# A change to a kernel

A Trainium2 kernel in raw Bass. Each change is traced through the code before it is run; then its result is given, and at the end why.

## The inputs

From the reference program:

~~~python
D_MODEL = 1024
BATCH = 1
SEQ = 256
DEPTH = 2
DEC_BATCH = 8
DEC_SEQ = 1
PAST_LEN = 2048
PAGE_SIZE = 128
POOL_WIDTH = D_MODEL // 2
LRU_WIDTH = D_MODEL - POOL_WIDTH
MIX_WIDTH = POOL_WIDTH + LRU_WIDTH
IN_WIDTH = POOL_WIDTH + 2 * LRU_WIDTH
POOL_WINDOWS = (2, 4, 8, 16)
N_POOL_GROUPS = len(POOL_WINDOWS)
POOL_GROUP_DIM = POOL_WIDTH // N_POOL_GROUPS
POOL_BUF = max(POOL_WINDOWS) - 1
N_LRU_HEADS = 8
LRU_HEAD_DIM = LRU_WIDTH // N_LRU_HEADS
CONV_WIDTH = 4
LRU_C = 8.0
D_FF = 128 * int(round(8 * D_MODEL / 3 / 128))
N_MOD = 9
ALPHA = (2 * DEPTH) ** 0.25
BETA = (8 * DEPTH) ** -0.25
LN_EPS = 1e-5
kernel_name = "hybrid_pool_rglru_macaron_deepnorm_step"
_drawn_inputs = setup_inputs
def setup_inputs(seed: int = 0) -> dict:
    key = jax.random.key(seed)
    ks = jax.random.split(key, 32)
    f32 = jnp.float32
    n = lambda k, s, sc: jax.random.normal(k, s, f32) * sc
    u = jax.random.uniform(ks[20], (DEPTH, LRU_WIDTH), f32, 0.9, 0.999)
    s = u ** (1.0 / LRU_C)
    lam = jnp.log(s) - jnp.log1p(-s)
    return {
        "x_prompt": n(ks[0], (BATCH, SEQ, D_MODEL), 1.0),
        "x_sample": n(ks[1], (DEC_BATCH, DEC_SEQ, D_MODEL), 1.0),
        "state_pool": n(ks[2], (DEPTH, DEC_BATCH, POOL_BUF, POOL_WIDTH), 1.0),
        "state_conv": n(ks[3], (DEPTH, DEC_BATCH, CONV_WIDTH - 1, LRU_WIDTH), 1.0),
        "state_rglru": n(ks[4], (DEPTH, DEC_BATCH, LRU_WIDTH), 0.5),
        "c_prompt": n(ks[5], (BATCH, D_MODEL), 1.0),
        "c_sample": n(ks[6], (DEC_BATCH, D_MODEL), 1.0),
        "w_ada": n(ks[7], (DEPTH, D_MODEL, N_MOD * D_MODEL), 0.1 * D_MODEL ** -0.5),
        "b_ada": n(ks[8], (DEPTH, N_MOD * D_MODEL), 0.01),
        "ffn1_wgu": n(ks[9], (DEPTH, D_MODEL, 2 * D_FF), D_MODEL ** -0.5),
        "ffn1_wdown": n(ks[10], (DEPTH, D_FF, D_MODEL), BETA * D_FF ** -0.5),
        "w_in": n(ks[11], (DEPTH, D_MODEL, IN_WIDTH), D_MODEL ** -0.5),
        "w_out": n(ks[12], (DEPTH, MIX_WIDTH, D_MODEL), BETA * MIX_WIDTH ** -0.5),
        "w_pool": n(ks[13], (DEPTH, N_POOL_GROUPS, POOL_GROUP_DIM, POOL_GROUP_DIM), POOL_GROUP_DIM ** -0.5),
        "pool_scale": 1.0 + n(ks[14], (DEPTH, POOL_WIDTH), 0.1),
        "conv_w": n(ks[15], (DEPTH, CONV_WIDTH, LRU_WIDTH), CONV_WIDTH ** -0.5),
        "conv_b": n(ks[16], (DEPTH, LRU_WIDTH), 0.01),
        "w_rg_a": n(ks[17], (DEPTH, N_LRU_HEADS, LRU_HEAD_DIM, LRU_HEAD_DIM), LRU_HEAD_DIM ** -0.5),
        "b_rg_a": n(ks[18], (DEPTH, LRU_WIDTH), 0.01),
        "w_rg_x": n(ks[19], (DEPTH, N_LRU_HEADS, LRU_HEAD_DIM, LRU_HEAD_DIM), LRU_HEAD_DIM ** -0.5),
        "b_rg_x": n(ks[21], (DEPTH, LRU_WIDTH), 0.01),
        "lru_lambda": lam,
        "ffn2_wgu": n(ks[22], (DEPTH, D_MODEL, 2 * D_FF), D_MODEL ** -0.5),
        "ffn2_wdown": n(ks[23], (DEPTH, D_FF, D_MODEL), BETA * D_FF ** -0.5),
        "ln_g": 1.0 + n(ks[24], (DEPTH, 3, D_MODEL), 0.02),
        "ln_b": n(ks[25], (DEPTH, 3, D_MODEL), 0.02),
    }
def setup_inputs(seed=0):
    import zlib
    import numpy as np
    out = dict(_drawn_inputs(seed))
    spreads = {}
    factors = {'b_rg_a': 26.194, 'b_rg_x': 8.0}
    for name, (base, spread) in spreads.items():
        noise = np.random.default_rng([zlib.crc32(name.encode()), seed]).standard_normal(out[name].shape)
        drawn = base * np.exp(spread * noise) if base else spread * noise
        out[name] = __import__('jax').numpy.asarray(drawn.astype(out[name].dtype))
    for name, factor in factors.items():
        out[name] = (out[name] * factor).astype(out[name].dtype)
    return out
~~~

## The kernel

This version passes the check below. Parts that the changes do not touch are left out, as marked.

~~~python
from contextlib import ExitStack
import concourse.bass as bass
from concourse import mybir
from concourse.alu_op_type import AluOpType as ALU
ACT = mybir.ActivationFunctionType
F32 = mybir.dt.float32
F32R = mybir.dt.float32r
AX_X = mybir.AxisListType.X
P = 128
SLOTS = 3
ADA_SLOTS = 4
WINDOWS = (2, 4, 8, 16)
VECTOR_STEPS = 174
class Own:
    def __init__(self, eng, sem):
        self.eng, self.sem, self.base, self.n = eng, sem, 0, 0
    def did(self, ins):
        ins.then_inc(self.sem, 1)
        self.n += 1
    def wait(self):
        self.eng.wait_ge(self.sem, self.base + self.n)
    def then(self, ins):
        self.did(ins)
        self.wait()
def trunk(nc: bass.Bass, x_prompt, x_sample, state_pool, state_conv, state_rglru, c_prompt, c_sample,
          w_ada, b_ada, ffn1_wgu, ffn1_wdown, w_in, w_out, w_pool, pool_scale, conv_w, conv_b,
          w_rg_a, b_rg_a, w_rg_x, b_rg_x, lru_lambda, ffn2_wgu, ffn2_wdown, ln_g, ln_b,
          y_prompt, y_sample, pool_prompt, conv_prompt, h_prompt, pool_sample, conv_sample, h_sample):
    DEPTH, D, _ = w_in.shape
    TP = x_prompt.shape[1]
    B = x_sample.shape[0]
    T = TP + B
    DT = D // P
    FT = ffn1_wdown.shape[1] // P
    WT = pool_scale.shape[1] // P
    BUF = state_pool.shape[2]
    CW = conv_w.shape[1]
    NMOD = w_ada.shape[2] // D
    HD = w_rg_a.shape[2]
    C = 1 + B
    ALPHA = (2 * DEPTH) ** 0.25
    EPS = 1e-5 / ALPHA ** 2
    LRU_C = 8.0
    assert (TP, DT, FT, WT, CW, HD, BUF) == (256, 8, 21, 4, 4, 64, 15)
    UP_UNITS, DOWN_UNITS, IN_UNITS, OUT_UNITS = FT, 12, 6, 6
    UNITS = 2 * (UP_UNITS + DOWN_UNITS) + IN_UNITS + OUT_UNITS
    UP = (0, UP_UNITS + DOWN_UNITS + IN_UNITS + OUT_UNITS)
    DOWN = (UP[0] + UP_UNITS, UP[1] + UP_UNITS)
    IN = DOWN[0] + DOWN_UNITS
    OUT = IN + IN_UNITS
    ROUNDS = UNITS // SLOTS
    assert UNITS % SLOTS == 0
    OUT_PLAN = [(0, 2, 0), (2, 3, 0), (5, 3, 0), (5, 3, 1), (2, 3, 1), (0, 2, 1)]
    S1, SC1, G1, S2, SC2, G2, S3, SC3, G3 = range(NMOD)
    CHUNKS = 4
    HALVES = 2
    PIECES = 4
    N_PARAM = 17
    with ExitStack() as ctx:
        def sb(name, shape, dt=F32, c=ctx):
            return c.enter_context(nc.sbuf_tensor(name, shape, dt))
        def sem(name):
            return ctx.enter_context(nc.semaphore(name))
# ... lines 64 to 78 left out
            ul = sb("ul", [P, WT, CW - 1 + T], c=c2)
            xc = sb("xc", [P, WT, T], c=c2)
            rg = sb("rg", [P, WT, T], c=c2)
            ig = sb("ig", [P, WT, T], c=c2)
# ... lines 83 to 99 left out
        last_ln = sb("last_ln", [P, 2, DT])
        spare = sb("spare", [P, 1])
        mod = sb("mod", [P, NMOD, DT, C])
# ... lines 103 to 112 left out
        pT = sb("pT", [P, NMOD * DT + 6 * DT])
# ... lines 114 to 118 left out
        small = sb("small", [P, WT, B])
        h0 = sb("h0", [P, WT, B])
        wp = sb("wp", [P, WT, P])
        wg = sb("wg", [P, 2, WT, P])
        bank = [ctx.enter_context(nc.psum_tensor(f"bank{i}", [P, 512], F32)) for i in range(8)]
        ADA_PART = (6, 7)
        ADA_OUT = [(6, 6)] * NMOD
        ADA_OUT[S1], ADA_OUT[SC1] = (3, 3), (6, 5)
        MEAN, VAR = 4, 5
        GATE_BANKS = (4, 5, 0, 1, 2, 3, 0, 1)
        bias_mod = pT[:, 0:NMOD * DT].rearrange("p (v m) -> p v m", v=NMOD)
        ln_gT = pT[:, NMOD * DT:NMOD * DT + 3 * DT].rearrange("p (v m) -> p v m", v=3)
        ln_bT = pT[:, NMOD * DT + 3 * DT:NMOD * DT + 6 * DT].rearrange("p (v m) -> p v m", v=3)
        pscT, cbT, baT, bxT, lamT = (qT[:, WT * i:WT * (i + 1)] for i in (0, 5, 6, 7, 8))
        cwT = qT[:, WT:5 * WT].rearrange("p (k m) -> p k m", k=CW)
        c8, nc8 = sp[:, 0], sp[:, 1]
        x_landed = sem("x_landed")
        c_landed = sem("c_landed")
        param_landed = sem("param_landed")
# ... lines 138 to 157 left out
        half_out = sem("half_out")
        mod_read = sem("mod_read")
# ... lines 160 to 175 left out
        xc_ready = sem("xc_ready")
# ... lines 177 to 198 left out
        vector_steps = sem("vector_steps")
# ... lines 200 to 207 left out
        def _(sync):
            with sync.Fori(0, DEPTH) as l:
                def slot_free(unit):
                    sync.wait_ge(lo_split, l * UNITS + unit + 1)
                def load_unit(unit, slot, halves):
                    slot_free(unit)
                    for dst, src in halves:
                        sync.dma_start(dst, src).then_inc(w_landed[slot], 16)
                def tiles(slot, c):
                    return raw[:, slot].rearrange("p (k c) -> p k c", c=c)
                def load_gate_up(f, tile, unit, slot):
                    half = raw[:, slot].rearrange("p (h k c) -> p h k c", h=2, c=P)
                    load_unit(unit, slot, [(half[:, h], gu_view[f][l, h, tile]) for h in range(2)])
                def load_down(f, pair, third, unit):
                    dst, src = tiles(third, 2 * P), down_view[f][l, third, pair]
                    load_unit(unit, third, [(dst[:, 0:4], src[:, 0:4]), (dst[:, 4:7], src[:, 4:7])])
                def load_ada(v, chunks=range(CHUNKS)):
                    for c in chunks:
                        sync.wait_ge(ada_used, l * (NMOD * CHUNKS) + (v * CHUNKS + c + 1))
                        sync.dma_start(ada_raw[:, c], ada_view[l, v, c // 2, c % 2]).then_inc(ada_landed[c], 16)
                def load_gate_ups(f, first, end=UP_UNITS // SLOTS):
                    with sync.Fori(first, end) as r:
                        for j in range(SLOTS):
                            load_gate_up(f, r * SLOTS + j, r * SLOTS + (UP[f] + j), j)
                def load_downs(f, first=0, end=DOWN_UNITS // SLOTS):
                    with sync.Fori(first, end) as pair:
                        for third in range(3):
                            load_down(f, pair, third, pair * SLOTS + (DOWN[f] + third))
                load_ada(S1)
                load_gate_up(0, 0, 0, 0)
                load_ada(SC1)
                load_gate_up(0, 1, 1, 1)
                load_gate_up(0, 2, 2, 2)
                load_gate_ups(0, 1, 4)
                load_ada(G1)
                load_gate_ups(0, 4)
                load_downs(0, 0, 2)
                load_ada(S2)
                load_downs(0, 2)
                load_ada(SC2)
                for i in range(IN_UNITS):
                    if i == 3:
                        load_ada(G2)
                    dst = tiles(i % SLOTS, 2 * P)
                    load_unit(IN + i, i % SLOTS, [(dst[:, 4 * k:4 * k + 4], in_view[l, i, :, 4 * k:4 * k + 4])
# ... lines 253 to 276 left out
        def _(pool):
# ... lines 278 to 280 left out
            pool.memset(eps[:], EPS).then_inc(consts, 1)
            pool.memset(wg[:], 0.0).then_inc(consts, 1)
            for g, w in enumerate(WINDOWS):
                pool.memset(inv_head[:, g, w - 1:16], 1.0 / w).then_inc(consts, 1)
# ... lines 285 to 294 left out
            with pool.Fori(0, DEPTH) as l:
                def load(dst, src):
                    pool.dma_start(dst, src).then_inc(param_landed, 16)
                lw = lambda a: a[l].rearrange("(r c) -> r c", c=P)
                nb, nl = NMOD * DT, 3 * DT
# ... lines 300 to 335 left out
        def _(pe):
            def transpose_rows(out, rows):
                return pe.transpose(out, rows, ident[0:rows.shape[0], 0:rows.shape[0]])
# ... lines 339 to 353 left out
            def layer(l):
                def unit_ready(unit):
                    pe.wait_ge(lo_split, l * UNITS + unit + (1 + SLOTS))
                def product(out, hi, lo, r_hi, r_lo, start, stop, done=None):
                    pe.matmul(out, hi, r_hi, start=start, stop=False)
                    pe.matmul(out, hi, r_lo, start=False, stop=False)
                    mm = pe.matmul(out, lo, r_hi, start=False, stop=stop)
                    if stop and done is not None:
                        mm.then_inc(done, 1)
                    return mm
                def weight(slot, i):
                    return w_hi[:, slot, i * P:(i + 1) * P], w_lo[:, slot, i * P:(i + 1) * P]
                def ada_part(v, h):
                    if h == 0 and v != SC1:
                        pe.wait_ge(mod_read, l * NMOD + (v + 1))
                    pe.wait_ge(part_ready, l * (NMOD * HALVES) + (v * HALVES + h + 1))
                    for k in range(DT):
                        c = 2 * h + k // 4
                        if k % 4 == 0:
                            pe.wait_ge(ada_landed[c], (l * NMOD + (v + 1)) * 16)
                        for g in range(4):
                            mm = pe.matmul(bank[ADA_PART[h]][32 * g:32 * g + 32, 0:P], cT[:, k, :],
                                           ada_raw[:, c, k % 4, g * P:(g + 1) * P], start=k == 0, stop=k == DT - 1,
                                           tile_position=(0, 32 * g))
                        if k % 4 == 3:
                            mm.then_inc(ada_used, 1)
                def ada_turn(v, h):
                    pe.wait_ge(part_ready, l * (NMOD * HALVES) + (v * HALVES + h + 3))
                    mm = pe.transpose(bank[ADA_OUT[v][h]][:, (h + 1) * P:(h + 2) * P], part[:, h], ident[:])
                    if h:
                        mm.then_inc(mod_out, 1)
                    elif v == SC1:
                        mm.then_inc(half_out, 1)
                def ada_rest(v):
                    ada_part(v, 1)
                    ada_turn(v, 0)
                    ada_turn(v, 1)
                def ada(v):
                    ada_part(v, 0)
                    ada_rest(v)
                def mean(i):
                    pe.wait_ge(sums_ready, l * 3 + (i + 1))
                    pe.matmul(bank[MEAN][:, 0:T], mean_w[:], zsum[:], start=True, stop=True).then_inc(stat_out, 1)
                def variance(i):
                    for m in range(DT):
                        if m % 2 == 0:
                            pe.wait_ge(squared, l * (3 * DT // 2) + (i * DT // 2 + m // 2 + 1))
                        mm = pe.matmul(bank[VAR][:, 0:T], mean_w[:], sq[:, m], start=m == 0, stop=m == DT - 1)
                    mm.then_inc(stat_out, 1)
                def turn_rows():
                    for b, src, a, n in ((2, up, TP, BUF + B), (3, ul, TP, CW - 1 + B), (4, hs, TP - 1, 1 + B)):
                        for m in range(WT):
                            t = pe.transpose(bank[b][0:n, m * P:(m + 1) * P], src[:, m, a:a + n], ident[:])
                        t.then_inc(rows_out, 1)
                def norm_beside(i, v, after):
                    ada_part(v, 0)
                    mean(i)
                    ada_rest(v)
                    variance(i)
                    ada_part(after, 0)
                    if i == 1:
                        turn_rows()
                    ada_part(after, 1)
                def keep_warm(n):
                    for _ in range(n):
                        pe.matmul(bank[ADA_PART[1]][:, 0:P], ident[:], ident[:], start=True, stop=True)
                def inputs_ready(first, k):
                    pe.wait_ge(m_ready, l * (3 * DT + 2) + (first + k + 1))
# ... lines 422 to 437 left out
                def feed_forward(f, vectors):
                    with pe.Fori(0, UP_UNITS // SLOTS) as r:
                        for j in range(SLOTS):
                            if j == 0 and f == 0:
                                pe.wait_ge(prep_read, l * 2 + 2)
                            if j == 1 and f == 1:
                                pe.wait_ge(rows_ready, l * 3 + 3)
                            unit_ready(r * SLOTS + (UP[f] + j))
                            turn = l * (2 * FT) + r * SLOTS + (f * FT + j + 1)
                            pe.wait_ge(gate_read, turn)
                            if j == 0:
                                pe.wait_ge(up_read, turn)
                                for k in range(DT):
                                    inputs_ready(f * (2 * DT + 2), k)
                                    product(bank[2 * j][:, 0:T], *weight(j, k), m_hi[:, k], m_lo[:, k],
                                            k == 0, k == DT - 1, gate_done)
                                    product(bank[2 * j + 1][:, 0:T], *weight(j, DT + k), m_hi[:, k], m_lo[:, k],
                                            k == 0, k == DT - 1, units_done)
                                continue
                            for k in range(DT):
                                product(bank[2 * j][:, 0:T], *weight(j, k), m_hi[:, k], m_lo[:, k],
                                        k == 0, k == DT - 1, gate_done)
                            pe.wait_ge(up_read, turn)
                            for k in range(DT):
                                product(bank[2 * j + 1][:, 0:T], *weight(j, DT + k), m_hi[:, k], m_lo[:, k],
                                        k == 0, k == DT - 1, units_done)
                    if f == 0:
                        ada_part(vectors[0], 0)
                        ada_part(vectors[0], 1)
                    for pair in range(4):
                        down_pair(f, pair, vectors[0])
                        if pair == 1 and len(vectors) > 1:
                            ada(vectors[1])
                ada(S1)
                ada_part(SC1, 0)
                pe.wait_ge(param_landed, (l + 1) * (16 * N_PARAM))
                for m in range(WT):
                    transpose_rows(bank[0][:, m * 120:(m + 1) * 120], s_rows[0:B * BUF, m * P:(m + 1) * P])
                for m in range(WT):
                    transpose_rows(bank[1][:, m * 32:(m + 1) * 32], r_rows[:, m * P:(m + 1) * P])
                transpose_rows(bank[1][:, 128:248], p_rows[0:120, :])
                transpose_rows(bank[1][:, 248:284], q_rows[0:36, :]).then_inc(prep_out, 1)
                ada_turn(SC1, 0)
                ada_part(SC1, 1)
                ada_turn(SC1, 1)
                feed_forward(0, [G1, S2])
                norm_beside(0, SC2, G2)
                def recurrence_gates():
                    pe.wait_ge(xc_ready, l + 1)
                    pe.wait_ge(gates_read, l * 2 + 1)
                    for i, b in enumerate(GATE_BANKS):
                        if i >= 6:
                            pe.wait_ge(sig_done, l * (2 * WT) + i - 3)
                        pe.matmul(bank[b][:, 0:T], wg[:, i // WT, i % WT, :], xc[:, i % WT, :],
                                  start=True, stop=True).then_inc(gate_mm, 1)
                for u in range(IN_UNITS):
                    if u == 1:
                        ada_turn(G2, 0)
                        ada_turn(G2, 1)
                    if u == 5:
                        recurrence_gates()
                        pe.wait_ge(sig_done, l * (2 * WT) + 2)
                    unit_ready(IN + u)
# ... lines 501 to 520 left out
                for i, (m0, n, kh) in enumerate(OUT_PLAN):
# ... lines 522 to 525 left out
                    if i == 2:
                        pe.wait_ge(mod_read, l * NMOD + (S3 + 2))
                    if i % 3 == 0:
                        inputs_ready(2 * DT, kh)
# ... lines 530 to 551 left out
        def _(act):
# ... lines 553 to 558 left out
            def layer(l):
                def split(unit, rounds, slot):
                    act.wait_ge(w_landed[slot], (l * ROUNDS + rounds + 1) * 32)
                    act.wait_ge(units_done, l * UNITS + unit + 1)
                    act.activation(w_hi[:, slot], raw[:, slot], ACT.Copy).then_inc(hi_split, 1)
                def split_at(unit):
                    split(unit, unit // SLOTS, unit % SLOTS)
                def ada_copy(v, halves=(0, 1)):
                    for h in halves:
                        act.wait_ge(ada_used, l * (NMOD * CHUNKS) + (v * CHUNKS + 2 * h + 2 + ADA_SLOTS))
                        act.activation(part[:, h], bank[ADA_PART[h]][:, 0:P], ACT.Copy).then_inc(part_ready, 1)
                def norm(i, v):
                    act.activation(spare[:], eps[:], ACT.Sqrt)
                    if v is not None:
                        ada_copy(v, (0,))
                    for g in range(DT // 2):
                        act.wait_ge(centred, l * (3 * DT // 2) + (i * DT // 2 + g + 1))
                        act.activation(sq[:, 2 * g:2 * g + 2], z[:, 2 * g:2 * g + 2], ACT.Square).then_inc(squared, 1)
                    if v is not None:
                        ada_copy(v, (1,))
                    act.wait_ge(stat_out, l * 6 + (2 * i + 2))
                    act.activation(rstd[:], bank[VAR][:, 0:T], ACT.Sqrt, bias=eps[:]).then_inc(std_ready, 1)
                def modulate(i, piece, m0=0, n=DT):
                    def full(m):
                        act.wait_ge(normed, l * (3 * DT) + (i * DT + m + 1))
                        act.activation(sq[:, m, 0:TP], z[:, m, 0:TP], ACT.Identity, scale=coef[:, 0, m, 0:1],
                                       bias=coef[:, 1, m, 0:1]).then_inc(m_full, 1)
                    def high(m):
                        act.wait_ge(m_full, l * (3 * DT) + (i * DT + m + 1))
                        act.activation(m_hi[:, m], sq[:, m], ACT.Copy).then_inc(m_hi_done, 1)
                    act.wait_ge(coef_ready, l * PIECES + (piece + 1))
                    full(m0)
                    act.wait_ge(sample_full, l * PIECES + (piece + 1))
                    high(m0)
                    full(m0 + 1)
                    for m in range(m0 + 2, m0 + n):
                        full(m)
                        high(m - 1)
                    high(m0 + n - 1)
                def feed_forward(f, vectors):
                    with act.Fori(0, UP_UNITS // SLOTS) as r:
                        for j in range(SLOTS):
                            n = UP[f] + j + 2
                            split(r * SLOTS + n, r + n // SLOTS, n % SLOTS)
                            turn = l * (2 * FT) + r * SLOTS + (f * FT + j + 1)
                            act.wait_ge(gate_done, turn)
                            act.activation(gate_act[:], bank[2 * j][:, 0:T], ACT.Silu).then_inc(gate_read, 1)
                            act.wait_ge(up_read, turn + 3)
                            act.activation(h_hi[:, r * SLOTS + j], h_full[:], ACT.Copy).then_inc(h_hi_done, 1)
                    ada_copy(vectors[0])
                    for i in range(DOWN_UNITS - (2 if f else 0)):
                        split_at(DOWN[f] + i + 2)
                        if i == 1 and f == 0:
                            act.wait_ge(lam_ready, l + 1)
                            act.activation(sp[:, 4], sp[:, 3], ACT.Exp).then_inc(lam_exp, 1)
                        if i == 5 and len(vectors) > 1:
                            ada_copy(vectors[1])
# ... lines 616 to 625 left out
                for i in range(IN_UNITS):
# ... lines 627 to 635 left out
                        o.then_inc(ul_copied, 1)
                    if i >= 4:
                        act.wait_ge(x_ready, l * (3 * DT) + 2 * DT)
                        act.wait_ge(units_done, l * UNITS + IN + i + 1 + SLOTS)
                        for j in range(2):
                            o = act.activation(z[:, WT + 2 * (i - 4) + j], bank[2 * (i % 3) + j][:, 0:T],
                                               ACT.Copy)
                        o.then_inc(gates_read, 1)
                    if i == 4:
                        for n, gb in enumerate(GATE_BANKS):
                            act.wait_ge(gate_mm, l * (2 * WT) + n + 1)
                            dst, b = ((rg, baT), (ig, bxT))[n // WT]
                            m = n % WT
                            act.activation(dst[:, m], bank[gb][:, 0:T], ACT.Sigmoid,
                                           bias=b[:, m:m + 1]).then_inc(sig_done, 1)
                        act.wait_ge(sig_done, (l + 1) * (2 * WT))
                        for m in range(WT):
                            act.activation(tt[:, m], rg[:, m], ACT.Tanh, scale=c8[:, m:m + 1])\
                               .then_inc(decay_done, 1)
                        for m in range(WT):
                            act.activation(av[:, m], rg[:, m], ACT.Exp, scale=nc8[:, m:m + 1])\
                               .then_inc(decay_done, 1)
                for g in range(WT):
# ... lines 659 to 662 left out
                act.activation(m_hi[:, 0:WT], z[:, 0:WT], ACT.Copy).then_inc(m_hi_done, 1)
                split_at(OUT + 1)
                ada_copy(S3, (0,))
                act.wait_ge(ratio_ready, l + 1)
                act.activation(rg[:], tt[:], ACT.Sqrt).then_inc(root_done, 1)
                ada_copy(S3, (1,))
                split_at(OUT + 2)
                act.wait_ge(gates_read, l * 2 + 2)
                act.activation(z[:, WT:], z[:, WT:], ACT.Gelu_apprx_tanh).then_inc(gelu_done, 1)
                act.wait_ge(ylru_done, l + 1)
                act.activation(m_hi[:, WT:], z[:, WT:], ACT.Copy).then_inc(m_hi_done, 1)
                for i in range(1, OUT_UNITS):
                    split_at(OUT + i + 2)
                norm(1, SC3)
                modulate(2, 3)
                feed_forward(1, [G3])
                norm(2, None)
            with act.Fori(0, DEPTH) as l:
                layer(l)
            for m in range(DT):
                act.wait_ge(normed, DEPTH * (3 * DT) + m + 1)
                act.activation(x[:, m], z[:, m], ACT.Identity, scale=ln_gT[:, 2, m:m + 1],
                               bias=ln_bT[:, 2, m:m + 1]).then_inc(final_x, 1)
        @block.vector
        def _(dve):
# ... lines 688 to 699 left out
            def layer(l):
                own.base, own.n = l * VECTOR_STEPS + prologue, 0
                def split(unit, slot):
                    dve.wait_ge(hi_split, l * UNITS + unit + 1)
                    dve.tensor_tensor(w_lo[:, slot], raw[:, slot], w_hi[:, slot].bitcast(F32), ALU.subtract)\
                       .then_inc(lo_split, 1)
                def half_turned(v, h):
                    return bank[ADA_OUT[v][h]][:, (h + 1) * P:(h + 2) * P]\
                        .rearrange("p (m c) -> p m c", c=32)[:, :, 0:C]
                def bias(v, m0, n):
                    return bias_mod[:, v, m0:m0 + n].unsqueeze(2).broadcast_to([P, n, C])
                def finish_vector(v):
                    dve.wait_ge(mod_out, l * NMOD + (v + 1))
                    if v == SC1:
                        dve.tensor_tensor(mod[:, v, 4:8], half_turned(v, 1), bias(v, 4, 4), ALU.add).then_inc(mod_read, 1)
                    else:
                        both = bank[ADA_OUT[v][0]][:, P:3 * P].rearrange("p (m c) -> p m c", c=32)[:, :, 0:C]
                        dve.tensor_tensor(mod[:, v], both, bias(v, 0, DT), ALU.add).then_inc(mod_read, 1)
                    if v in (G1, G2, G3):
                        factor = (1.0 if v == G2 else 0.5) / ALPHA
                        dve.wait_ge(mod_read, l * NMOD + (v + 2))
                        own.did(dve.tensor_scalar(mod[:, v], mod[:, v], factor, factor, ALU.mult, ALU.add))
                def coefficients(shift, scale, g, b, m0=0, n=DT):
                    own.wait()
                    t = slice(m0, m0 + n)
                    g, b = (a[:, t].unsqueeze(2).broadcast_to([P, n, C]) for a in (g, b))
                    own.then(dve.tensor_tensor(coef[:, 1, t], mod[:, scale, t], b, ALU.mult))
                    own.did(dve.tensor_tensor(coef[:, 1, t], coef[:, 1, t], mod[:, shift, t], ALU.add))
                    dve.tensor_tensor(coef[:, 0, t], mod[:, scale, t], g, ALU.mult).then_inc(coef_ready, 1)
                def modulate_samples(piece, m0=0, n=DT):
                    t = slice(m0, m0 + n)
                    dve.wait_ge(coef_ready, l * PIECES + (piece + 1))
                    own.then(dve.tensor_tensor(sq[:, t, TP:T], z[:, t, TP:T], coef[:, 0, t, 1:C], ALU.mult))
                    dve.tensor_tensor(sq[:, t, TP:T], sq[:, t, TP:T], coef[:, 1, t, 1:C], ALU.add)\
                       .then_inc(sample_full, 1)
                def split_input(i, m0=0, n=DT):
                    for m in range(m0, m0 + n):
                        dve.wait_ge(m_hi_done, l * (3 * DT + 2) + (m + 1 + (0, DT, 2 * DT + 2)[i]))
                        dve.tensor_tensor(m_lo[:, m], sq[:, m], m_hi[:, m].bitcast(F32), ALU.subtract)\
                           .then_inc(m_ready, 1)
                def residual(tiles, gate, read, first, last):
                    own.wait()
                    for m, b in tiles:
                        dve.wait_ge(x_ready, l * (3 * DT) + ({G1: 0, G2: DT, G3: 2 * DT}[gate] + m + 1))
                        own.did(dve.scalar_tensor_tensor(z[:, m, 0:TP], bank[b][:, 0:TP], mod[:, gate, m, 0:1],
                                                         x[:, m, 0:TP], ALU.mult, ALU.add))
# ... lines 746 to 760 left out
                def norm(i, shift=None, scale=None, units=()):
                    dve.wait_ge(stat_out, l * 6 + (2 * i + 1))
                    for g in range(DT // 2):
                        a = 2 * g
                        dve.tensor_tensor(z[:, a:a + 2], z[:, a:a + 2],
                                          bank[MEAN][:, 0:T].unsqueeze(1).broadcast_to([P, 2, T]),
                                          ALU.subtract).then_inc(centred, 1)
                    for unit in units:
                        split(unit, unit % SLOTS)
                    if scale is not None:
                        finish_vector(scale)
                        dve.wait_ge(mod_read, l * NMOD + (scale + 2))
                        coefficients(shift, scale, ln_gT[:, i], ln_bT[:, i])
                    dve.wait_ge(centred, (l * 3 + (i + 1)) * (DT // 2))
                    dve.wait_ge(std_ready, l * 3 + (i + 1))
                    own.did(dve.reciprocal(rstd[:], rstd[:]))
                    own.wait()
                    for m in range(DT):
                        o = dve.tensor_tensor(z[:, m, 0:TP], z[:, m, 0:TP], rstd[:, 0:TP], ALU.mult)
                        if m == 0:
                            own.did(o)
                            dve.tensor_tensor(z[:, :, TP:T], z[:, :, TP:T],
                                              rstd[:, TP:T].unsqueeze(1).broadcast_to([P, DT, B]), ALU.mult)\
                               .then_inc(normed, 1)
                            if scale is not None:
                                dve.wait_ge(normed, l * (3 * DT) + ((i + 1) * DT + 1))
                                modulate_samples(i + 2)
                        else:
                            o.then_inc(normed, 1)
                def negative_lambda():
                    own.did(dve.tensor_scalar(sp[:, 2], lamT, -1.0, None, ALU.mult))
                    own.wait()
                    dve.tensor_tensor(sp[:, 3], sp[:, 2], lamT, ALU.min).then_inc(lam_ready, 1)
                    dve.wait_ge(lam_ready, l + 1)
# ... lines 795 to 809 left out
                def feed_forward(f, gate, between):
                    with dve.Fori(0, UP_UNITS // SLOTS) as r:
                        for j in range(SLOTS):
                            n = UP[f] + j + 2
                            split(r * SLOTS + n, n % SLOTS)
                            turn = l * (2 * FT) + r * SLOTS + (f * FT + j + 1)
                            dve.wait_ge(units_done, l * UNITS + r * SLOTS + (UP[f] + j + 1 + SLOTS))
                            dve.wait_ge(gate_read, turn + 3)
                            dve.wait_ge(h_ready, turn)
                            dve.tensor_tensor(h_full[:], gate_act[:], bank[2 * j + 1][:, 0:T], ALU.mult)\
                               .then_inc(up_read, 1)
                            dve.wait_ge(h_hi_done, turn)
                            dve.tensor_tensor(h_lo[:, r * SLOTS + j], h_full[:],
                                              h_hi[:, r * SLOTS + j].bitcast(F32), ALU.subtract)\
                               .then_inc(h_ready, 1)
                    for i in range(DOWN_UNITS):
                        n = DOWN[f] + i + 2
                        if n < UNITS and i < DOWN_UNITS - 1:
                            split(n, n % SLOTS)
                        if i == 0 and f == 0:
                            negative_lambda()
                        if i == 1:
                            finish_vector(between[0])
                        if i == 3 and f == 0:
                            softplus()
                        if i == 5 and len(between) > 1:
                            finish_vector(between[1])
                        if i % 3 == 2:
                            pair = i // 3
                            dve.wait_ge(units_done, l * UNITS + (DOWN[f] + i + 1 + SLOTS))
                            residual([(2 * pair + i, 2 * (pair % 2) + i) for i in range(2)], gate,
                                     (pair_read, l * 8 + (f * 4 + pair + 1 + 2)), 0, DT - 1)
                split(0, 0)
                dve.wait_ge(prep_out, l + 1)
                own.did(dve.tensor_copy(pT[:], bank[1][:, 128:248]))
                own.wait()
                scales = bias_mod[:, SC1::SC2 - SC1]
                own.did(dve.tensor_scalar(scales, scales, 1.0, None, ALU.add))
                own.did(dve.tensor_copy(qT[:], bank[1][:, 248:284]))
                turned = bank[1][:, 0:WT * 32].rearrange("p (m r) -> p m r", r=32)
                for m in range(WT):
                    own.did(dve.tensor_copy(uls[:, m, :, 0:CW - 1],
                                            turned[:, m, 0:B * (CW - 1)].rearrange("p (b t) -> p b t", b=B)))
                dve.tensor_copy(h0[:], turned[:, :, 24:24 + B]).then_inc(prep_read, 1)
                for m in range(WT):
                    o = dve.tensor_copy(us[:, m, :, 0:BUF],
                                        bank[0][:, m * B * BUF:(m + 1) * B * BUF].rearrange("p (b t) -> p b t", b=B))
                    if m < WT - 1:
                        own.did(o)
                    else:
                        o.then_inc(prep_read, 1)
                dve.wait_ge(prep_read, (l + 1) * 2)
                finish_vector(S1)
                dve.wait_ge(half_out, l + 1)
                own.did(dve.tensor_tensor(mod[:, SC1, 0:4], half_turned(SC1, 0), bias(SC1, 0, 4), ALU.add))
                dve.wait_ge(mod_read, l * NMOD + (S1 + 2))
                coefficients(S1, SC1, last_ln[:, 0], last_ln[:, 1], 0, 4)
                modulate_samples(0, 0, 4)
                split_input(0, 0, 4)
                finish_vector(SC1)
                dve.wait_ge(mod_read, l * NMOD + (SC1 + 2))
                coefficients(S1, SC1, last_ln[:, 0], last_ln[:, 1], 4, 4)
                modulate_samples(1, 4, 4)
                split_input(0, 4, 4)
                dve.wait_ge(x_ready, l * (3 * DT) + DT)
                own.did(dve.tensor_copy(last_ln[:, 0], ln_gT[:, 2]))
                own.did(dve.tensor_copy(last_ln[:, 1], ln_bT[:, 2]))
# ... lines 877 to 880 left out
                own.did(dve.memset(up[:, :, 0:BUF], 0.0))
                own.did(dve.memset(ul[:, :, 0:CW - 1], 0.0))
                def convolve(tiles):
                    for m in tiles:
                        own.did(dve.tensor_scalar(xc[:, m, 0:TP], ul[:, m, 0:TP], cwT[:, 0, m:m + 1],
                                                  cbT[:, m:m + 1], ALU.mult, ALU.add))
                    own.wait()
                    for k in range(1, CW):
                        for m in tiles:
                            own.did(dve.scalar_tensor_tensor(xc[:, m, 0:TP], ul[:, m, k:k + TP], cwT[:, k, m:m + 1],
                                                             xc[:, m, 0:TP], ALU.mult, ALU.add))
                        own.wait()
                def convolve_samples():
                    taps = cwT.rearrange("p k m -> p m k").unsqueeze(2).broadcast_to([P, WT, B, CW])
                    own.then(dve.tensor_tensor(prod[:], uls[:], taps, ALU.mult))
                    own.then(dve.tensor_reduce(small[:], prod[:], AX_X, ALU.add))
                    dve.tensor_tensor(xc[:, :, TP:T], small[:], cbT.unsqueeze(2).broadcast_to([P, WT, B]), ALU.add)\
                       .then_inc(xc_ready, 1)
                def window_sums():
                    own.wait()
                    dve.wait_ge(up_copied, l * 2 + 2)
                    own.then(dve.tensor_tensor(win_a[:, :, 1:TP + BUF], up[:, :, 1:TP + BUF], up[:, :, 0:TP + BUF - 1],
                                               ALU.add))
                    for g, (dst, src) in ((1, (win_b, win_a)), (2, (win_a, win_b)), (3, (win_b, win_a))):
                        w = WINDOWS[g]
                        own.then(dve.tensor_tensor(dst[:, g:WT, w - 1:TP + BUF], src[:, g:WT, w - 1:TP + BUF],
                                                   src[:, g:WT, w // 2 - 1:TP + BUF - w // 2], ALU.add))
                def windows():
                    dve.wait_ge(x_ready, l * (3 * DT) + 2 * DT)
                    own.wait()
                    own.did(dve.tensor_copy(us[:, :, :, BUF], up[:, :, BUF + TP:]))
                    for g, w in enumerate(WINDOWS):
                        own.did(dve.scalar_tensor_tensor(z[:, g, 0:TP], (win_a, win_b)[g % 2][:, g, BUF:BUF + TP], 1.0 / w,
                                                         up[:, g, BUF:BUF + TP], ALU.mult, ALU.subtract))
                    own.wait()
                    for g, w in enumerate(WINDOWS):
                        own.did(dve.tensor_tensor(z[:, g, 0:16], (win_a, win_b)[g % 2][:, g, BUF:BUF + 16],
                                                  inv_head[:, g], ALU.mult))
                        own.did(dve.tensor_reduce(small[:, g], us[:, g, :, BUF + 1 - w:BUF + 1], AX_X, ALU.add))
                    own.wait()
                    own.did(dve.tensor_tensor(z[:, 0:WT, 0:16], z[:, 0:WT, 0:16], up[:, :, BUF:BUF + 16], ALU.subtract))
                    for g, w in enumerate(WINDOWS):
# ... lines 923 to 927 left out
                for i in range(4):
                    split(IN + i + 2, (IN + i + 2) % SLOTS)
                    if i < 2:
                        dve.wait_ge(units_done, l * UNITS + (IN + i + 1 + SLOTS))
                        own.did(dve.tensor_copy(up[:, 2 * i, BUF:BUF + T], bank[2 * i][:, 0:T]))
                        dve.tensor_copy(up[:, 2 * i + 1, BUF:BUF + T], bank[2 * i + 1][:, 0:T]).then_inc(up_copied, 1)
                own.wait()
                dve.wait_ge(ul_copied, l * 2 + 1)
                convolve((0, 1))
                dve.wait_ge(ul_copied, l * 2 + 2)
                own.then(dve.tensor_copy(uls[:, :, :, CW - 1], ul[:, :, CW - 1 + TP:]))
                convolve((2, 3))
                convolve_samples()
                finish_vector(G2)
                split(OUT, OUT % SLOTS)
                window_sums()
                windows()
                dve.wait_ge(sig_done, (l + 1) * (2 * WT))
                own.did(dve.tensor_tensor(ig[:], ig[:], xc[:], ALU.mult))
                dve.wait_ge(decay_done, (l + 1) * (2 * WT))
                own.then(dve.tensor_tensor(rg[:], av[:], av[:], ALU.mult))
                dve.scalar_tensor_tensor(tt[:], rg[:], 1.0, tt[:], ALU.add, ALU.mult).then_inc(ratio_ready, 1)
                own.did(dve.tensor_tensor(hs[:, :, TP:T], av[:, :, TP:T], h0[:], ALU.mult))
                dve.wait_ge(m_hi_done, l * (3 * DT + 2) + (2 * DT + 1))
# ... lines 952 to 956 left out
                for m in range(WT):
                    own.did(dve.tensor_tensor_scan(hs[:, m, 0:TP], av[:, m, 0:TP], ig[:, m, 0:TP], 0.0,
                                                   ALU.mult, ALU.add))
                own.then(dve.tensor_tensor(hs[:, :, TP:T], hs[:, :, TP:T], ig[:, :, TP:T], ALU.add))
                own.wait()
                finish_vector(S3)
                split(OUT + 2, (OUT + 2) % SLOTS)
                dve.wait_ge(gelu_done, l + 1)
                dve.tensor_tensor(z[:, WT:], z[:, WT:], hs[:], ALU.mult).then_inc(ylru_done, 1)
                dve.wait_ge(m_hi_done, l * (3 * DT + 2) + (2 * DT + 2))
                dve.tensor_tensor(m_lo[:, WT:], z[:, WT:], m_hi[:, WT:].bitcast(F32), ALU.subtract)\
                   .then_inc(m_ready, 1)
                for i, (m0, n, kh) in enumerate(OUT_PLAN):
                    if 0 < i < OUT_UNITS - 2:
                        split(OUT + i + 2, (OUT + i + 2) % SLOTS)
                    if kh:
                        dve.wait_ge(units_done, l * UNITS + (OUT + i + 1 + SLOTS))
                        residual([(m, m) for m in range(m0, m0 + n)], G2, (out_read, l * 3 + (i - 2)), 5, 1)
                def turn_rows():
                    for i, (b, n) in enumerate(((2, BUF + B), (3, CW - 1 + B), (4, 1 + B))):
                        dve.wait_ge(rows_out, l * 3 + i + 1)
                        dve.tensor_copy(s_rows[32 * i:32 * i + n, :], bank[b][0:n, :]).then_inc(rows_ready, 1)
                norm(1, S3, SC3, [UP[1], UP[1] + 1])
# ... lines 980 to 991 left out
_INS = ['x_prompt', 'x_sample', 'state_pool', 'state_conv', 'state_rglru', 'c_prompt', 'c_sample', 'w_ada', 'b_ada',
        'ffn1_wgu', 'ffn1_wdown', 'w_in', 'w_out', 'w_pool', 'pool_scale', 'conv_w', 'conv_b', 'w_rg_a', 'b_rg_a',
        'w_rg_x', 'b_rg_x', 'lru_lambda', 'ffn2_wgu', 'ffn2_wdown', 'ln_g', 'ln_b']
def kernel(**inputs):
# ... lines 996 to 1006 left out
    for name in _INS:
        a = _np.ascontiguousarray(inputs[name])
        arrays[f"in_{name}_dram"] = a
        args.append(nc.dram_tensor(f"in_{name}_dram", a.shape, _mybir.dt.from_np(a.dtype), kind="ExternalInput").ap())
    for i, shape in enumerate(outs):
        args.append(nc.dram_tensor(f"out_{i}_dram", shape, _mybir.dt.float32, kind="ExternalOutput").ap())
# ... lines 1013 to 1016 left out
~~~

## The check

Each version is built for the chip and then run in the instruction-level simulator with its race detector on. The run must end, and the outputs must be finite and agree with the reference within bounds. A version can fail by a data race, a semaphore race, a deadlock, NaN or inf, wrong values, a read of memory that it has not written, or a refusal by the build. The simulator fills memory that was never written with NaN and refuses most reads of bytes that still belong to an earlier tile.

## Change 1, to the kernel above

~~~diff
--- before.py
+++ after.py
@@ -10,7 +10,7 @@
 SLOTS = 3
 ADA_SLOTS = 4
 WINDOWS = (2, 4, 8, 16)
-VECTOR_STEPS = 174
+VECTOR_STEPS = 173
 class Own:
     def __init__(self, eng, sem):
         self.eng, self.sem, self.base, self.n = eng, sem, 0, 0
@@ -125,7 +125,7 @@
         ADA_OUT = [(6, 6)] * NMOD
         ADA_OUT[S1], ADA_OUT[SC1] = (3, 3), (6, 5)
         MEAN, VAR = 4, 5
-        GATE_BANKS = (4, 5, 0, 1, 2, 3, 0, 1)
+        GATES = ((0, 0, 4), (0, 1, 5), (1, 0, 0), (1, 1, 1), (0, 2, 2), (0, 3, 3), (1, 2, 0), (1, 3, 1))
         bias_mod = pT[:, 0:NMOD * DT].rearrange("p (v m) -> p v m", v=NMOD)
         ln_gT = pT[:, NMOD * DT:NMOD * DT + 3 * DT].rearrange("p (v m) -> p v m", v=3)
         ln_bT = pT[:, NMOD * DT + 3 * DT:NMOD * DT + 6 * DT].rearrange("p (v m) -> p v m", v=3)
@@ -238,9 +238,11 @@
                 load_ada(SC1)
                 load_gate_up(0, 1, 1, 1)
                 load_gate_up(0, 2, 2, 2)
-                load_gate_ups(0, 1, 4)
-                load_ada(G1)
-                load_gate_ups(0, 4)
+                for r in range(1, 1 + CHUNKS):
+                    for j in range(SLOTS):
+                        load_gate_up(0, r * SLOTS + j, r * SLOTS + j, j)
+                    load_ada(G1, (r - 1,))
+                load_gate_ups(0, 1 + CHUNKS)
                 load_downs(0, 0, 2)
                 load_ada(S2)
                 load_downs(0, 2)
@@ -469,7 +471,6 @@
                         if pair == 1 and len(vectors) > 1:
                             ada(vectors[1])
                 ada(S1)
-                ada_part(SC1, 0)
                 pe.wait_ge(param_landed, (l + 1) * (16 * N_PARAM))
                 for m in range(WT):
                     transpose_rows(bank[0][:, m * 120:(m + 1) * 120], s_rows[0:B * BUF, m * P:(m + 1) * P])
@@ -477,18 +478,20 @@
                     transpose_rows(bank[1][:, m * 32:(m + 1) * 32], r_rows[:, m * P:(m + 1) * P])
                 transpose_rows(bank[1][:, 128:248], p_rows[0:120, :])
                 transpose_rows(bank[1][:, 248:284], q_rows[0:36, :]).then_inc(prep_out, 1)
+                ada_part(SC1, 0)
                 ada_turn(SC1, 0)
                 ada_part(SC1, 1)
                 ada_turn(SC1, 1)
                 feed_forward(0, [G1, S2])
                 norm_beside(0, SC2, G2)
                 def recurrence_gates():
-                    pe.wait_ge(xc_ready, l + 1)
                     pe.wait_ge(gates_read, l * 2 + 1)
-                    for i, b in enumerate(GATE_BANKS):
+                    for i, (kind, m, b) in enumerate(GATES):
+                        if i in (0, 4):
+                            pe.wait_ge(xc_ready, l * 2 + i // 4 + 1)
                         if i >= 6:
                             pe.wait_ge(sig_done, l * (2 * WT) + i - 3)
-                        pe.matmul(bank[b][:, 0:T], wg[:, i // WT, i % WT, :], xc[:, i % WT, :],
+                        pe.matmul(bank[b][:, 0:T], wg[:, kind, m, :], xc[:, m, :],
                                   start=True, stop=True).then_inc(gate_mm, 1)
                 for u in range(IN_UNITS):
                     if u == 1:
@@ -642,11 +645,10 @@
                                                ACT.Copy)
                         o.then_inc(gates_read, 1)
                     if i == 4:
-                        for n, gb in enumerate(GATE_BANKS):
+                        for n, (kind, m, gate_bank) in enumerate(GATES):
                             act.wait_ge(gate_mm, l * (2 * WT) + n + 1)
-                            dst, b = ((rg, baT), (ig, bxT))[n // WT]
-                            m = n % WT
-                            act.activation(dst[:, m], bank[gb][:, 0:T], ACT.Sigmoid,
+                            dst, b = ((rg, baT), (ig, bxT))[kind]
+                            act.activation(dst[:, m], bank[gate_bank][:, 0:T], ACT.Sigmoid,
                                            bias=b[:, m:m + 1]).then_inc(sig_done, 1)
                         act.wait_ge(sig_done, (l + 1) * (2 * WT))
                         for m in range(WT):
@@ -669,9 +671,10 @@
                 split_at(OUT + 2)
                 act.wait_ge(gates_read, l * 2 + 2)
                 act.activation(z[:, WT:], z[:, WT:], ACT.Gelu_apprx_tanh).then_inc(gelu_done, 1)
+                split_at(OUT + 3)
                 act.wait_ge(ylru_done, l + 1)
                 act.activation(m_hi[:, WT:], z[:, WT:], ACT.Copy).then_inc(m_hi_done, 1)
-                for i in range(1, OUT_UNITS):
+                for i in range(2, OUT_UNITS):
                     split_at(OUT + i + 2)
                 norm(1, SC3)
                 modulate(2, 3)
@@ -846,6 +849,12 @@
                 scales = bias_mod[:, SC1::SC2 - SC1]
                 own.did(dve.tensor_scalar(scales, scales, 1.0, None, ALU.add))
                 own.did(dve.tensor_copy(qT[:], bank[1][:, 248:284]))
+                finish_vector(S1)
+                dve.wait_ge(half_out, l + 1)
+                own.did(dve.tensor_tensor(mod[:, SC1, 0:4], half_turned(SC1, 0), bias(SC1, 0, 4), ALU.add))
+                dve.wait_ge(mod_read, l * NMOD + (S1 + 2))
+                coefficients(S1, SC1, last_ln[:, 0], last_ln[:, 1], 0, 4)
+                modulate_samples(0, 0, 4)
                 turned = bank[1][:, 0:WT * 32].rearrange("p (m r) -> p m r", r=32)
                 for m in range(WT):
                     own.did(dve.tensor_copy(uls[:, m, :, 0:CW - 1],
@@ -859,12 +868,6 @@
                     else:
                         o.then_inc(prep_read, 1)
                 dve.wait_ge(prep_read, (l + 1) * 2)
-                finish_vector(S1)
-                dve.wait_ge(half_out, l + 1)
-                own.did(dve.tensor_tensor(mod[:, SC1, 0:4], half_turned(SC1, 0), bias(SC1, 0, 4), ALU.add))
-                dve.wait_ge(mod_read, l * NMOD + (S1 + 2))
-                coefficients(S1, SC1, last_ln[:, 0], last_ln[:, 1], 0, 4)
-                modulate_samples(0, 0, 4)
                 split_input(0, 0, 4)
                 finish_vector(SC1)
                 dve.wait_ge(mod_read, l * NMOD + (SC1 + 2))
@@ -887,8 +890,12 @@
                     own.wait()
                     for k in range(1, CW):
                         for m in tiles:
-                            own.did(dve.scalar_tensor_tensor(xc[:, m, 0:TP], ul[:, m, k:k + TP], cwT[:, k, m:m + 1],
-                                                             xc[:, m, 0:TP], ALU.mult, ALU.add))
+                            o = dve.scalar_tensor_tensor(xc[:, m, 0:TP], ul[:, m, k:k + TP], cwT[:, k, m:m + 1],
+                                                         xc[:, m, 0:TP], ALU.mult, ALU.add)
+                            if (k, m) == (CW - 1, WT - 1):
+                                o.then_inc(xc_ready, 1)
+                            else:
+                                own.did(o)
                         own.wait()
                 def convolve_samples():
                     taps = cwT.rearrange("p k m -> p m k").unsqueeze(2).broadcast_to([P, WT, B, CW])
@@ -936,8 +943,8 @@
                 convolve((0, 1))
                 dve.wait_ge(ul_copied, l * 2 + 2)
                 own.then(dve.tensor_copy(uls[:, :, :, CW - 1], ul[:, :, CW - 1 + TP:]))
+                convolve_samples()
                 convolve((2, 3))
-                convolve_samples()
                 finish_vector(G2)
                 split(OUT, OUT % SLOTS)
                 window_sums()
@@ -963,11 +970,12 @@
                 split(OUT + 2, (OUT + 2) % SLOTS)
                 dve.wait_ge(gelu_done, l + 1)
                 dve.tensor_tensor(z[:, WT:], z[:, WT:], hs[:], ALU.mult).then_inc(ylru_done, 1)
+                split(OUT + 3, (OUT + 3) % SLOTS)
                 dve.wait_ge(m_hi_done, l * (3 * DT + 2) + (2 * DT + 2))
                 dve.tensor_tensor(m_lo[:, WT:], z[:, WT:], m_hi[:, WT:].bitcast(F32), ALU.subtract)\
                    .then_inc(m_ready, 1)
                 for i, (m0, n, kh) in enumerate(OUT_PLAN):
-                    if 0 < i < OUT_UNITS - 2:
+                    if 1 < i < OUT_UNITS - 2:
                         split(OUT + i + 2, (OUT + i + 2) % SLOTS)
                     if kh:
                         dve.wait_ge(units_done, l * UNITS + (OUT + i + 1 + SLOTS))
~~~

### Trace

1. The hunks, in the diff's order.
- `VECTOR_STEPS` goes from 174 to 173 (base of `own`).
- `GATE_BANKS` becomes `GATES`, triples of kind, tile and bank.
- Sync: `load_ada(G1)` is spread chunk by chunk over up rounds 1 to 4 (`ada_raw`, `ada_landed`, `w_landed`).
- PE: `ada_part(SC1, 0)` (bank 6) moves behind the prep transposes (banks 0, 1). The gates wait on `xc_ready` twice.
- ACT: sigmoids follow `GATES`; `split_at(OUT + 3)` moves ahead of `ylru_done`.
- DVE: the S1/SC1 first-half block moves between the `qT` copy and the `uls` copies. The last convolve step increments `xc_ready`, `convolve_samples()` precedes `convolve((2, 3))`, and `split(OUT + 3)` moves earlier.

2. `VECTOR_STEPS`. One `own.did` per layer is lost: at (k, m) = (3, 3) the instruction takes `o.then_inc(xc_ready, 1)`. All other DVE blocks are moved with their counts intact, so 174 - 1 = 173 and layer 1's base agrees.

3. Gate banks. The third entries read 4, 5, 0, 1, 2, 3, 0, 1, the old sequence. At i = 6 the wait is `sig_done` 8l + 3, the sigmoid n = 2 that read bank 0; at i = 7 it is 8l + 4, the reader of bank 1. Unit 5 still waits for 8l + 2, the readers of banks 4 and 5. Each (kind, m) pair occurs once, and ACT uses the same list for `dst`, bias and bank. This closes.

4. `xc_ready`. Per layer DVE gives 2l + 1 at the end of `convolve_samples` and 2l + 2 at k = 3, m = 3. PE waits 2l + 1 at i = 0 and 2l + 2 at i = 4. Gates 0 to 3 read tiles 0 and 1: their prompt columns are closed by the trailing `own.wait()` of `convolve((0, 1))`, their sample columns by the increment itself. Gates 4 to 7 read tiles 2 and 3; the increment sits on the last of two DVE instructions in a strict FIFO, as the Trainium skill's PSUM page calls that queue. Does any DVE read of `xc[:, 3]` miss a wait, now that `own` skips it? The product `ig[:] * xc[:]` stands behind `sig_done` (l + 1)*8, which passes through PE's second wait. Closed.

5. Convolution order. `uls[..., CW - 1]` is written with `own.then` before `convolve_samples`, after `ul_copied` 2l + 2. The two parts write disjoint columns, TP:T and 0:TP. ACT can now write `rg[:, 0:2]` and `ig[:, 0:2]` while DVE convolves tiles 2 and 3; DVE then touches `ul` and `xc`, which are separate names of the same context, and `cwT` and `cbT`, slices of `qT`.

6. Sync. Rounds r = 1..4 load units 3..14 and chunks 0..3 of G1; `load_gate_ups(0, 5)` loads units 15..20. Chunk c of G1 waits `ada_used` 36l + 9 + c. With four initial credits, S1 brings the count to 8 and SC1 to 12, all before PE's `feed_forward`. Could sync block a load that SC1 needs? SC1's loads precede this block. No cycle.

7. OUT + 3. ACT's `split_at(OUT + 3)` waits for unit OUT + 0. That unit is `(0, 2, 0)`, kh = 0, whose inputs need the pool half only; that half's `m_hi` is issued earlier on ACT, and DVE waits for `m_hi_done` 2*DT + 1 well before. DVE's loop now splits OUT + 4 and OUT + 5, ACT's runs OUT + 4 to OUT + 7; none is lost or doubled. Part of the PE waits is left out here; the printed ones show no cycle.

8. PE's moved `ada_part(SC1, 0)`. It writes bank 6 after `part_ready` 18l + 3, ACT's copy of S1's half 0. The transposes write banks 0 and 1 only. Then `ada_turn(SC1, 0)` increments `half_out`. That turn writes bank 6 too, and after it bank 6 is next written by G1's part, which waits on `mod_read`. No bank fault arises.

9. DVE's moved block, in new order:
`own.did(dve.tensor_copy(pT[:], ...))`, `own.wait()`, `own.did(dve.tensor_scalar(scales, scales, 1.0, None, ALU.add))`, `own.did(... qT ...)`, `finish_vector(S1)`, `dve.wait_ge(half_out, l + 1)`, then the add into `mod[:, SC1, 0:4]` with `bias(SC1, 0, 4)`.
`scales` is `bias_mod[:, SC1::SC2 - SC1]`, vectors 1, 4, 7: columns 8..15, 32..39, 56..63 of `pT`. `bias(SC1, 0, 4)` reads columns 8..11, which the `scales` instruction writes. `finish_vector(S1)` reads columns 0..7, which the waited `pT` copy wrote, so that read is closed.

10. Does anything order the `scales` write before the `bias(SC1, 0, 4)` read? The only `own.wait()` stands before `scales`. `finish_vector(S1)` waits on `mod_out` and, S1 not being a gate, does not wait on `mod_read`. `half_out` comes from PE's turn of SC1, which follows `part_ready` and `ada_landed`; printed producers of these are ACT copies of PE's products and DMAs gated by `ada_used`, with none waiting for DVE's `scales` or anything after it. `wait_ge(mod_read, ...)` and the `own.wait()` in `coefficients` both come after the add.

11. What closed it before? `dve.wait_ge(prep_read, (l + 1) * 2)`, a wait on DVE's own later completions, stood ahead of `finish_vector(S1)` and the add. It now stands behind the whole block.

12. Is FIFO order on DVE enough? The Trainium skill's VectorE page says the drain does not make a same-engine read after write safe and that a semaphore is needed. It also reports that one intervening operation removed the stale read in a measurement, and here the `qT` copy and the S1 add intervene. That is a timing observation and orders nothing for a detector. The kernel itself keeps `own.wait()` between convolve taps even though another tile's instruction intervenes. The access pair is therefore unordered in every layer.

13. The rest of the moved block. `coefficients` opens with `own.wait()`, covering the half add; `mod_read` covers S1. `modulate_samples(0, 0, 4)` waits `coef_ready`. No wait depends on `prep_read`, so PE's later wait on `prep_read` 2l + 2 is still met.

14. Weighing. Gates, loads, step count and splits close by their waits. The remaining fault is the read of `pT` columns 8..11 after the unwaited `scales` write, present from layer 0 on every schedule. The values would probably still come out right, so the forecast is that the race detector reports a read after write on `pT` first.

Verdict before the run: it fails with a data race (chance of passing: 10 in 100).

### Result

The version failed with a data race.

~~~text
RaceCondition: Single-core race (core 0)
READ(pT) without proper synchronization with prior op WRITE(pT) which is DVE instruction #14, but this READ is only synchronized with DVE instructions through #13.
Prior Instruction I-5391 : DVE TensorScalarPtr wait:S[vector_steps]>=R[DVE_tmp_5388] out=[dt.float32@pT_set+8:[[120, 128], [24, 3], [1, 8]]] in=[dt.float32@pT_set+8:[[120, 128], [24, 3], [1, 8]], 1] op0=AluOpType.add reverse0=False op1=AluOpType.bypass reverse1=False apply_transpose=False is_tensor_scalar_addr=False is_scalar_tensor_tensor=False is_tensor_tensor_scan=False negate_second_output=False  update:S[vector_steps]++1
Current Instruction I-5400 : DVE TensorTensor wait:S[half_out]>=R[DVE_tmp_5382] out=[dt.float32@mod_set+72:[[648, 128], [1, 36]]] in=[dt.float32@bank6_set+128:[[512, 128], [32, 4], [1, 9]], dt.float32@pT_set+8:[[120, 128], [1, 4], [0, 9]]] op=AluOpType.add  update:S[vector_steps]++1
~~~

## Trying a fix

Step 10 found it: I-5391, DVE #14, is the `scales` add over `pT` columns from 8 by 24s, and I-5400 is the `mod[:, SC1, 0:4]` add reading from column 8, synchronized only through #13. An `own.wait()` directly before the reader supplies the missing order.

~~~diff
--- before.py
+++ after.py
@@ -852,4 +852,5 @@
                 finish_vector(S1)
                 dve.wait_ge(half_out, l + 1)
+                own.wait()
                 own.did(dve.tensor_tensor(mod[:, SC1, 0:4], half_turned(SC1, 0), bias(SC1, 0, 4), ALU.add))
                 dve.wait_ge(mod_read, l * NMOD + (S1 + 2))
~~~

The wait asks for every counted DVE step up to the `qT` copy, so it includes `scales`. It adds no increment, so `VECTOR_STEPS` stays 173, and both counted writers are already issued, so it cannot deadlock. `coefficients` still waits for the half add. The printed gate, convolution and split waits close; the remaining risk is a hidden fault resting on left-out lines. Chance of passing: 88 in 100.

The patched version passed the check.

The pass confirms the cause and the cure: the wait puts the `scales` write before the read. The patched version was not run on a chip. The wait also takes in the `qT` copy, which this read does not need, but the moved block stays where the change put it. Another place to mend, which was not run, is the `scales` line itself, with `own.then` in place of `own.did`. No other hunk was tested alone.

## Why change 1 failed

The deciding rule, from the message and the Trainium skill's VectorE page, is that a same-engine read after write on DVE is not ordered by itself and needs synchronization, a wait or an explicit drain. In the passing kernel `dve.wait_ge(prep_read, (l + 1) * 2)` gave it: its increments come from later DVE copies, so it also covered `scales`.

For a chip the harm is unclear: that page says one intervening operation removed the stale reads, and here two intervene.

The trace in hindsight. The forecast was right. Steps 9 to 11 decided it, and step 12 rightly refuses to count the intervening operations as order.

Step 7 rested partly on left-out PE lines. The patched version keeps the gates, loads and splits unchanged and passes, which settles those doubts in the simulator.

To carry over. When a block moves ahead of a semaphore wait on the same Vector engine, list every earlier write which that wait also covered, and check that for each operand the block reads, some wait ahead of the read covers the operand's last write. A wait that merely stands between the two, as the one on `half_out` does here, is not enough.
